# A change to a kernel

A Trainium2 kernel in Tile. Each change is traced through the code before it is run; then its result is given, and at the end why.

## The inputs

From the reference program:

~~~python
D_MODEL = 1024
BATCH = 1
SEQ = 1024
DEPTH = 1
CHUNK = 64
Q_BLOCK = 128
HEAD_DIM = 64
FOX_HEADS = 8
DSA_HEADS = 8
IDX_HEADS = 8
IDX_DIM = 32
TOPK_MAX = 256
ROPE_THETA = 500000.0
ROPE_FRACTION = 4
D_FF = 2816
N_SUBLAYERS = 3
NORM_EPS = 1e-6
FOX_WIDTH = FOX_HEADS * HEAD_DIM
DSA_WIDTH = DSA_HEADS * HEAD_DIM
IN_SIZES = (FOX_WIDTH, FOX_WIDTH, FOX_WIDTH, FOX_HEADS, DSA_WIDTH, HEAD_DIM, HEAD_DIM, IDX_HEADS * IDX_DIM, IDX_DIM, IDX_HEADS, D_MODEL, D_MODEL)
D_IN = sum(IN_SIZES)
kernel_name = 'hybrid_fox_dsa_macaron_block'
_drawn_inputs = setup_inputs
def setup_inputs(seed: int = 0) -> dict:
    key = jax.random.key(seed)
    ks = jax.random.split(key, 24)
    L = DEPTH
    def nrm(k, shape, fan_in, gain=1.0):
        return jax.random.normal(k, shape, jnp.float32) * (gain * fan_in ** -0.5)
    x = jax.random.normal(ks[0], (BATCH, SEQ, D_MODEL), jnp.float32)
    c = jax.random.normal(ks[1], (BATCH, D_MODEL), jnp.float32)
    offsets = jax.random.randint(ks[2], (BATCH, 1), 0, 1024) * CHUNK
    positions = (offsets + jnp.arange(SEQ, dtype=jnp.int32)[None, :]).astype(jnp.int32)
    ada_w = nrm(ks[3], (L, D_MODEL, 3 * N_SUBLAYERS * D_MODEL), D_MODEL, 0.5)
    ada_b = 0.02 * jax.random.normal(ks[4], (L, 3 * N_SUBLAYERS * D_MODEL), jnp.float32)
    norm_g = 1.0 + 0.05 * jax.random.normal(ks[5], (L, N_SUBLAYERS, D_MODEL), jnp.float32)
    ffn1_w1 = nrm(ks[6], (L, D_MODEL, D_FF), D_MODEL)
    ffn1_w3 = nrm(ks[7], (L, D_MODEL, D_FF), D_MODEL)
    ffn1_w2 = nrm(ks[8], (L, D_FF, D_MODEL), D_FF)
    w_in = nrm(ks[9], (L, D_MODEL, D_IN), D_MODEL)
    fox_f_bias = 2.0 + 0.1 * jax.random.normal(ks[10], (L, FOX_HEADS), jnp.float32)
    fox_qk_g = 1.0 + 0.05 * jax.random.normal(ks[11], (L, 2, HEAD_DIM), jnp.float32)
    dsa_qk_g = 1.0 + 0.05 * jax.random.normal(ks[12], (L, 2, HEAD_DIM), jnp.float32)
    w_br_fox = nrm(ks[13], (L, FOX_WIDTH, D_MODEL), FOX_WIDTH)
    w_br_dsa = nrm(ks[14], (L, DSA_WIDTH, D_MODEL), DSA_WIDTH)
    w_out = nrm(ks[15], (L, D_MODEL, D_MODEL), D_MODEL)
    ffn2_w1 = nrm(ks[16], (L, D_MODEL, D_FF), D_MODEL)
    ffn2_w3 = nrm(ks[17], (L, D_MODEL, D_FF), D_MODEL)
    ffn2_w2 = nrm(ks[18], (L, D_FF, D_MODEL), D_FF)
    return {'x': x, 'c': c, 'positions': positions, 'ada_w': ada_w, 'ada_b': ada_b,
            'norm_g': norm_g, 'ffn1_w1': ffn1_w1, 'ffn1_w3': ffn1_w3, 'ffn1_w2': ffn1_w2,
            'w_in': w_in, 'fox_f_bias': fox_f_bias, 'fox_qk_g': fox_qk_g, 'dsa_qk_g': dsa_qk_g,
            'w_br_fox': w_br_fox, 'w_br_dsa': w_br_dsa, 'w_out': w_out,
            'ffn2_w1': ffn2_w1, 'ffn2_w3': ffn2_w3, 'ffn2_w2': ffn2_w2}
def setup_inputs(seed=0):
    import zlib
    import numpy as np
    out = dict(_drawn_inputs(seed))
    spreads = {}
    factors = {'ada_b': 3.705, 'norm_g': 4.454, 'fox_f_bias': 64.0, 'fox_qk_g': 8.0, 'dsa_qk_g': 8.0}
    for name, (base, spread) in spreads.items():
        noise = np.random.default_rng([zlib.crc32(name.encode()), seed]).standard_normal(out[name].shape)
        drawn = base * np.exp(spread * noise) if base else spread * noise
        out[name] = jnp.asarray(drawn.astype(out[name].dtype))
    for name, factor in factors.items():
        out[name] = (out[name] * factor).astype(out[name].dtype)
    return out
~~~

## The kernel

This version passes the check below. Parts that the changes do not touch are left out, as marked.

~~~python
from contextlib import ExitStack
import numpy as np
import concourse.bass as bass
import concourse.tile as tile
from concourse import mybir
F32 = mybir.dt.float32
F32R = mybir.dt.float32r
BF16 = mybir.dt.bfloat16
U32 = mybir.dt.uint32
I32 = mybir.dt.int32
U16 = mybir.dt.uint16
AF = mybir.ActivationFunctionType
ALU = mybir.AluOpType
AX = mybir.AxisListType
PSUM = bass.MemoryType.PSUM
DRAM = bass.MemoryType.DRAM
D = 1024
T = 1024
FF = 2816
NF = FF // 128
H = 512
EPS = 1e-6
BIG = 1e30
# ... lines 24 to 31 left out
def split(k, hi, lo, src, act=True):
    nc = k.nc
    if act:
        nc.scalar.activation(hi, src, AF.Copy)
    else:
        nc.vector.tensor_copy(hi, src)
    nc.vector.tensor_sub(lo, src, hi.bitcast(F32))
def mm3(k, out, w_hi, w_lo, m_hi, m_lo, start, stop):
    mm = k.nc.tensor.matmul
    mm(out, w_hi, m_hi, start=start, stop=False)
    mm(out, w_hi, m_lo, start=False, stop=False)
    mm(out, w_lo, m_hi, start=False, stop=stop)
def rsqrt(k, y, v, pool, tag):
    nc = k.nc
    a = pool.tile(list(v.shape), F32, tag=tag, name=tag, bufs=2)
    nc.vector.tensor_scalar(a.bitcast(U32), v.bitcast(U32), 1, None, op0=ALU.logical_shift_right)
    nc.vector.tensor_scalar(y.bitcast(U32), a.bitcast(U32), -1.0, float(0x5F3759DF), op0=ALU.mult, op1=ALU.add)
    for _ in range(3):
# ... lines 50 to 79 stand in the diff
def norm_spread(k, r, ptile):
    rb = ptile()
    for b in range(4):
# ... lines 83 to 97 stand in the diff
            scaled(c + 1)
        t = u[c]
        nc.scalar.activation(t, t, AF.Identity, scale=k.A[:, s * 8 + c:s * 8 + c + 1],
                             bias=k.mod[:, 3 * s * 8 + c:3 * s * 8 + c + 1])
        a, b = k.h_tile(hf), k.h_tile(hf)
# ... lines 103 to 110 stand in the diff
        self.raws = [(p, n) for p, _, n in pools for _ in range(n)]
        self.i = self.j = 0
    def raw(self):
        p, n = self.raws[self.j % len(self.raws)]
        self.j += 1
        return p.tile([128, D], F32, tag="wr", name="wr", bufs=n)
    def pair(self):
        p, n = self.split[self.i % len(self.split)]
        self.i += 1
        return tuple(p.tile([128, D], F32R, tag=t, name=t, bufs=n) for t in ("wh", "wl"))
def load_w(k, src, n):
    nc = k.nc
    raw = k.w.raw()
    nc.sync.dma_start(raw[:, :n], src)
    hi, lo = k.w.pair()
    nc.scalar.activation(hi[:, :n], raw[:, :n], AF.Copy)
    k.lo_eng.tensor_sub(lo[:, :n], raw[:, :n], hi[:, :n].bitcast(F32))
    return hi, lo
def t512(k, dt=F32, name="t", home="c"):
    p, tag, n = k.homes[home]
    return p.tile([128, H], dt, tag=tag, name=name, bufs=n)
class Halves:
    def __init__(self, k, pool, halves, engines):
        self.k, self.pool, self.halves, self.engines, self.n = k, pool, halves, engines, 0
    def split(self, src):
        nc = self.k.nc
        hi, lo = (self.pool.tile([128, H], F32R, tag=t, name=t, bufs=self.halves) for t in ("wh", "wl"))
        nc.scalar.activation(hi, src, AF.Copy)
        self.engines[self.n % len(self.engines)].tensor_sub(lo, src, hi.bitcast(F32))
        self.n += 1
        return hi, lo
    def raw(self, src, i, home="c", name="wr"):
# ... lines 143 to 152 stand in the diff
def proj_t(k, ps, w, hf):
    hi, lo = w
    for c in range(8):
        cs = slice(c * 128, c * 128 + 128)
        mm3(k, ps, hi[:, cs], lo[:, cs], k.hh[hf][c], k.hl[hf][c], c == 0, c == 7)
        yield
def load_group(k, src, n):
    return [load_w(k, src[i], 2 * n) for i in range(4)]
# ... lines 161 to 168 stand in the diff
def sview(ps, w):
    n, m = chunks(w)
# ... lines 171 to 218 left out
    x1 = x[:, :, :, 0:half]
# ... lines 220 to 228 left out
NA = 432
O_IK, O_DK, O_DV, O_IW, O_FF = 256, 288, 352, 416, 424
def group_a(k, w, tk, dst, ptile):
    ps = ptile()
    proj_n(k, ps[:, :NA], w, NA, tk)
    k.nc.scalar.activation(dst, ps[:, :NA], AF.Copy)
# ... lines 235 to 238 left out
    nc.vector.tensor_reduce(v, sq, axis=AX.X, op=ALU.add)
# ... lines 240 to 253 left out
    sq = tmp.tile([128, T], F32, tag="ir", name="dksq", bufs=2)[:, 0:512]
# ... lines 255 to 280 left out
    for hf in range(2):
# ... lines 282 to 302 left out
    for hf in range(2):
# ... lines 304 to 307 left out
    for h0 in (0, 2, 4, 6):
# ... lines 309 to 343 left out
    f = lambda nm: tmp.tile([128, 6], F32, name="tk" + nm, bufs=1)
# ... lines 345 to 352 left out
        lo, hi = s16[:, :, 0], s16[:, :, 1]
        hs[qb], ls[qb] = (tmp.tile([128, n], U16, name=f"tk{x}{qb}") for x in "hl")
        a = tmp.tile([128, T], U16, tag="tka", name="tka", bufs=1)[:, :n]
        nc.vector.tensor_scalar(a, hi, 32768.0, 65535.0, op0=ALU.is_ge, op1=ALU.mult)
# ... lines 357 to 390 left out
    ku, kl, m = (tmp.tile([128, 6], U32, name="tk" + x, bufs=1) for x in ("ku", "kl", "m"))
# ... lines 392 to 403 left out
        e, y = (tmp.tile([128, T], BF16, tag="tk" + x, name="tk" + x, bufs=1)[:, :w] for x in "ey")
# ... lines 405 to 410 left out
        nc.vector.tensor_scalar(y, s, t, BIG, op0=ALU.is_lt, op1=ALU.mult)
# ... lines 412 to 417 left out
def group(k, src, n, ptile, wide, done, weight=1.9):
    if not wide:
        w = load_group(k, src, n)
        for tk in range(8):
# ... lines 422 to 427 left out
    ps = []
    for i in range(4):
        hi, lo = next(src)
        for tk in range(8):
# ... lines 432 to 443 left out
def squares(k, tmp, v, t, tk):
    sq = tmp.tile([128, 512], F32, tag="fsq", name="fsq", bufs=1)
    k.nc.scalar.activation(sq.rearrange("p (a b) -> p a b", a=2), t[:, tk - 1:tk + 1, 0:256], AF.Square)
    k.nc.vector.tensor_reduce(v[:, tk - 1:tk + 1, :], sq.rearrange("p (a b c) -> p a b c", a=2, b=4), axis=AX.X,
                              op=ALU.add)
def fox_group(k, p, tmp, src, pr, ptile, wide=False):
# ... lines 450 to 452 left out
    def done(tk, ps):
        nc.scalar.activation(t[:, tk, :], ps[:, :384], AF.Copy)
        if tk % 2:
            later(k, 1, lambda: squares(k, tmp, v, t, tk))
# ... lines 457 to 464 left out
    def done(tk, ps):
        nc.scalar.activation(t[:, tk, :], ps[:, :256], AF.Copy)
        if tk % 2:
            later(k, 1, lambda: squares(k, tmp, v, t, tk))
# ... lines 469 to 477 left out
def later(k, n, fn):
    k.tails.append((k.now + n, fn))
# ... lines 480 to 486 left out
    def __init__(self, k, parts, n):
        self.k, self.parts, self.q, self.n = k, list(parts), [], n
        self.fill(n)
# ... lines 490 to 497 left out
def gates(k, ws, hf, tmp, ptile, fine=1):
# ... lines 499 to 502 left out
        ps = ptile()
# ... lines 504 to 508 left out
        nc.scalar.activation(t, ps, AF.Tanh, scale=0.5)
        later(k, 2, lambda b=b, t=t: nc.sync.dma_start(k.d_gate[b, :, hf * H:hf * H + H], t))
# ... lines 511 to 522 left out
    for hf in range(2):
# ... lines 524 to 526 left out
        sl = slice(hf * H, hf * H + H)
# ... lines 528 to 543 left out
    for hf in range(2):
# ... lines 545 to 547 left out
        sl = slice(hf * H, hf * H + H)
# ... lines 549 to 569 left out
        ps = ps2()
# ... lines 571 to 581 left out
        nc.vector.tensor_tensor_reduce(pview(t, w), sview(ps, w), pview(hd.addend(qb), w), op0=ALU.add, op1=ALU.min,
                                       scale=1.0, scalar=3e38, accum_out=mn[:, 0:1])
# ... lines 584 to 591 left out
    py = ps_y()
# ... lines 593 to 602 left out
    last = None
# ... lines 604 to 621 left out
        last = (g, hi, lo)
# ... lines 623 to 629 left out
    t = k.ap0.tile([128, 8, 128], F32, tag="nat", name="nat", bufs=2)
# ... lines 631 to 668 left out
def attention(k, p, kind, npairs, out, ps2, ps_t, ps_y):
    pend = None
    yield from pair_heads(k, p, kind, 0, ps_t, out)
    for pr in range(npairs):
        heads = k.ready
        prep = pair_heads(k, p, kind, pr + 1, ps_t, out) if pr + 1 < npairs else iter(())
        for hi, hd in enumerate(heads):
            for j in range(4):
# ... lines 677 to 679 left out
                pend = (hd, j, hd.pr)
                if hi == 1:
                    for _ in range(2):
                        next(prep, None)
# ... lines 684 to 809 stand in the diff
    def pair(src, home="c"):
        a, b = t512(k, F32R, "h", home), t512(k, F32R, "h", home)
        split(k, a, b, src)
# ... lines 813 to 825 left out
    t3 = []
    def first(c):
        b12, b22, b11 = x[c][1], x[c + 4][1], x[c][0]
        t, t2 = t512(k, name="t3"), t512(k, name="t2")
        nc.vector.tensor_sub(t, b22, b12)
        t3.append(t)
        nc.vector.tensor_add(t2, b11, t)
        return pair(t2, "h1"), t2
    k.B["t2"], t2 = [], []
    def more(c):
        a, b = first(c)
        k.B["t2"].append(a)
        t2.append(b)
    for c in range(4):
        apply(c)
        apply(c + 4)
        if c:
            more(c - 1)
    more(3)
    yield
    k.B["t3"] = [pair(t, "h1") for t in t3]
    yield
    for c in range(4):
        nc.gpsimd.tensor_sub(x[c][1], x[c][1], x[c][0])
    k.B["t1"] = [pair(x[c][1]) for c in range(4)]
    yield
    for c in range(4):
        nc.vector.tensor_sub(x[c + 4][0], x[c + 4][0], t2[c])
    k.B["t4"] = [pair(x[c + 4][0]) for c in range(4)]
    yield
    k.B["b22"] = [pair(x[c + 4][1]) for c in range(4)]
    yield
OPERANDS = ("b11", "b21", "b22", "t1", "t2", "t3", "t4")
class UpPair:
    def __init__(self, k, i, w13, wq, bank, d_g):
# ... lines 861 to 874 stand in the diff
            sub(self.s2[m], self.a22[m], self.a21[m])
    def sum14(self, eng):
# ... lines 877 to 881 left out
        ps = self.bank()
# ... lines 883 to 886 left out
    def tile(self):
        return t512(self.k, name="z")
# ... lines 889 to 891 left out
    def steps(self):
# ... lines 893 to 911 left out
            result(m, "b11", plus(tile(), product(self.a12[m], "b21"), u[m]))
# ... lines 913 to 917 left out
            v[m] = plus(tile(), product(self.a21[m], "t3"), u[m])
# ... lines 919 to 921 left out
            result(m, "b22", plus(tile(), ps, v[m]))
# ... lines 923 to 927 left out
        for m in range(2):
            result(m, "b12", plus(u[m], product(self.a12[m], "b22"), u[m]))
            if m == 1:
                t = tile()
                nc.vector.tensor_sub(t, g["b22"], g["b12"])
# ... lines 933 to 935 left out
                t2 = tile()
                nc.vector.tensor_add(t2, g["b11"], t)
                store("t2", t2)
                t4 = tile()
                nc.vector.tensor_sub(t4, g["b21"], t2)
# ... lines 941 to 951 stand in the diff
            nc.sync.dma_start(d, t)
    for i, n in order:
        p = pairs[i]
        if n == (8 if i < 2 else 4):
            p.sum14(nc.vector if i < 2 else nc.gpsimd)
        if n == 5 and HEAD - 1 <= i < PAIRS - 1:
# ... lines 958 to 964 stand in the diff
            ahead()
        next(p.run)
        k.up_step += 1
# ... lines 968 to 983 stand in the diff
        i, half = (q, n[0] == "a" and n[1] == "2") if n[2] == "1" else (q + PAIRS, n[1] == "2")
        self.a[n][q] = self.wq.raw(self.w2[i], int(half), self.homes.pop(0), "a")
    def loads(self, upto):
        while self.loaded < min(upto, 7 * PAIRS):
            p, q = divmod(self.loaded, PAIRS)
            for n in (("a11",), ("a12", "a21"), ("a22",), (), (), (), ())[p]:
                self.load_a(n, q)
            t = self.g[p, q] = t512(self.k, name="g")
            self.k.nc.sync.dma_start(t, self.d_g[q, OPERANDS.index(self.ORDER[p][1])])
            for n, m in {0: [(q - 5, 0)] if q >= 5 else [], 2: [(q, 1)], 3: [(4 + q, 1), (4 + q, 0)]}.get(p, []):
                if n < (4 if p < 3 else 8):
                    t = self.x[n][m] = t512(self.k, name="xc")
                    self.x_in(t, n, m)
            self.loaded += 1
# ... lines 998 to 1000 left out
            nc.vector.tensor_sub(a["a11"], a["a11"], a["a21"])
        elif n == "s2":
            t = self.a["s2"][q] = t512(self.k, name="s2")
            nc.vector.tensor_sub(t, a["a22"], a["a11"])
        elif n == "s1":
            nc.vector.tensor_add(a["a21"], a["a21"], a["a22"])
        elif n == "s4":
            nc.vector.tensor_sub(a["a12"], a["a12"], a["s2"])
    def add(self, i, j, d, ps):
        k, db = self.k, 4 * i + d
        t = self.x[db][j]
        k.nc.vector.scalar_tensor_tensor(t, ps, k.G[:, self.s * 8 + db:self.s * 8 + db + 1], t, op0=ALU.mult, op1=ALU.add)
    def out(self, p, d, ps):
        u, add, done, nc = self.u, self.add, self.done, self.k.nc
# ... lines 1015 to 1024 left out
        elif p == 3:
            nc.vector.tensor_add(u[d], ps, u[d])
# ... lines 1027 to 1042 stand in the diff
            ops = []
            def mms(d, q):
                w, m = ops[q]
                c = slice(d * 128, d * 128 + 128)
# ... lines 1047 to 1052 stand in the diff
                w = self.wq.split(self.a[first][q])
                ops.append((w, self.wq.split(self.g.pop((p, q)))))
                if early not in (None, "s2"):
# ... lines 1056 to 1058 left out
                        mms(d, q)
            for d in range(4):
# ... lines 1061 to 1067 stand in the diff
        for pr in range(4):
            a = p.tile([128, T], F32R, tag="yw", name="yh", bufs=16)
            b = p.tile([128, T], F32R, tag="yw", name="yl", bufs=16)
            for hf in range(2):
                sl = slice(hf * H, hf * H + H)
                t = k.h_tile(hf, F32)
                nc.sync.dma_start(t, k.d_y[br][pr][:, sl])
                split(k, a[:, sl], b[:, sl], t)
# ... lines 1076 to 1082 stand in the diff
                for hf in range(2):
                    ps[br, i, hf] = q = pt1()
                    for kb in range(4):
                        sl = slice(hf * H, hf * H + H)
                        a, b = y[br * 4 + kb]
                        mm3(k, q, *part4(w[i], br * 4 + kb), a[:, sl], b[:, sl], kb == 0, kb == 3)
        for i in range(2):
# ... lines 1090 to 1096 stand in the diff
                nc.gpsimd.tensor_add(t[0], t[0], t[1])
                a, b = k.h_tile(hf), k.h_tile(hf)
                split(k, a, b, t[0])
                m[hf][d0 + i] = (a, b)
    return m
def mixer_out(k, m, x, wout, pt1, steps):
    nc = k.nc
    raws = []
# ... lines 1105 to 1111 left out
        hf, d2 = n // 8, n % 8
        w = [k.wq.split(t) for t in raws[n]]
        load(n + 3)
        ps = pt1()
        for db in range(8):
            mm3(k, ps, *part4(w, db), *m[hf][db], db == 0, db == 7)
        xs = x[d2][hf]
# ... lines 1119 to 1123 left out
    at = [0] * len(gens)
# ... lines 1125 to 1129 left out
    for g, _ in gens:
        for _ in g:
            pass
def beside(gen, n, main, total):
    done, sum_ = 0, 0.0
# ... lines 1135 to 1139 left out
    for _ in gen:
        pass
def at(main, gen, steps):
    for i, w in enumerate(main):
        if i in steps:
            next(gen, None)
        yield w
    for _ in gen:
        pass
# ... lines 1149 to 1156 left out
def chain(*gens):
    for g in gens:
        yield from g
def layer(tc, xT, c, pos, ada_w, ada_b, ng, inv, w13a, w2a, w_a, w_f, w_q, w_g, fb, fg, dg, wbr, wout, w13b, w2b, out):
    with ExitStack() as es:
        k = K()
        k.nc = nc = tc.nc
        def pool(stack, name, **kw):
            if kw.get("space") != DRAM:
                kw["reuse_waits"] = "tile"
            return stack.enter_context(tc.tile_pool(name=name, bufs=1, **kw))
        k.c = pool(es, "const")
        h1s = ExitStack()
        hp = [None, pool(h1s, "h1")]
        k.h_tile = lambda hf, dt=F32R: hp[hf].tile([128, H], dt, tag="h", name="h", bufs=16)
        dp = pool(es, "dram", space=DRAM)
        k.ada_w = ada_w
        cst = lambda shape, dt, nm: k.c.tile(shape, dt, name=nm)
        def const_in(shape, nm, src):
            t = cst(shape, F32, nm)
            nc.sync.dma_start(t, src)
            return t
# ... lines 1179 to 1181 left out
        k.ones_col = cst([128, 1], F32, "ones_col")
        nc.vector.memset(k.ones_col, 1.0)
        k.ident = cst([128, 128], F32, "ident")
        k.ident_r = cst([128, 128], F32R, "ident_r")
        k.ident_b = cst([128, 128], BF16, "ident_b")
        k.causal_b = cst([128, 128], BF16, "causal_b")
        k.mod = cst([128, 72], F32, "mod")
        k.A = cst([128, 24], F32, "A")
        k.G = cst([128, 24], F32, "G")
# ... lines 1191 to 1198 stand in the diff
        k.d_dkv = dram([128, 8, 128], "d_dkv")
        k.d_f = dram([8, T], "d_f")
        k.d_qkv = [dram([128, 8, 384], f"d_qkv{i}") for i in range(4)]
        k.d_dq = [dram([128, 8, 128], f"d_dq{i}") for i in range(4)]
# ... lines 1203 to 1258 stand in the diff
                nc.vector.tensor_scalar(k.g_dq, k.g_dq, -0.125, None, op0=ALU.mult)
                g2 = const_in([128, 2], "g2", fg)
                k.g_fk = g2[:, 1:2]
# ... lines 1262 to 1293 stand in the diff
        k.mask = {qb: sp.tile([128, (qb + 1) * 128], BF16, name=f"mk{qb}") for qb in range(2)}
# ... lines 1295 to 1298 left out
        with ExitStack() as ph:
            fp = pool(ph, "fox")
            ip = pool(ph, "idx")
            pp = pool(ph, "ps2", space=PSUM)
# ... lines 1303 to 1332 left out
        with ExitStack() as ph:
# ... lines 1334 to 1338 left out
            py = lambda: pp.tile([128, H], F32, tag="py", name="py", bufs=2)
# ... lines 1340 to 1347 left out
            def dsa():
# ... lines 1349 to 1352 left out
                yield from attention(k, ap, "dsa", 4, k.d_y[1], p2, pt, py)
            weave((chain(attention(k, ap, "fox", 4, k.d_y[0], p2, pt, py), dsa()), 300), (masks(k, mp), 40), (gates(k, ws, 1, ap, py), 144))
# ... lines 1355 to 1361 stand in the diff
            h1s.close()
            hp[1] = pool(ph, "h1b")
            hp[0] = pool(ph, "h0b")
# ... lines 1365 to 1378 stand in the diff
            def keep(j):
# ... lines 1380 to 1388 stand in the diff
                wq.engines = [nc.vector]
            more = lambda hf: next(ops[hf], None)
            mixer_out(k, m, x, wout, bank, {
# ... lines 1392 to 1405 stand in the diff
    w = np.stack([w1, w3]).reshape(2, 8, 128, NF, 128)
    return np.ascontiguousarray(w.transpose(3, 2, 0, 1, 4).reshape(NF, 128, 2, D))
# ... lines 1408 to 1441 left out
def kernel(**inputs):
# ... lines 1443 to 1446 left out
    for name, a in layout(**{n: np.asarray(v) for n, v in inputs.items()}).items():
        arrays[f"in_{name}"] = a
        args.append(nc.dram_tensor(f"in_{name}", a.shape, mybir.dt.from_np(a.dtype), kind="ExternalInput").ap())
    args.append(nc.dram_tensor("out_dram", (8, 128, T), F32, kind="ExternalOutput").ap())
# ... lines 1451 to 1455 left out
~~~

## The check

Each version is built for the chip and then run in the instruction-level simulator with its race detector on. The run must end, and the outputs must be finite and agree with the reference within bounds. A version can fail by a data race, a semaphore race, a deadlock, NaN or inf, wrong values, a read of memory that it has not written, or a refusal by the build. The simulator fills memory that was never written with NaN and refuses most reads of bytes that still belong to an earlier tile. Tile gives a tile its slot at its first write; tiles of one tag take their slots in the order in which the code first writes them, while other ready work may be reordered; a deadlock over slots is found when the kernel is built. The race detector takes semaphore waits and drains, with what follows from them, as order. Queue order serves between TensorE's matmuls and transposes, except in the row-tile case below; on another engine it does not order a compute instruction's write after an earlier compute instruction's read, whatever the distance. It also counts as data races, when nothing orders them, two engines on one PSUM bank and 32-partition quadrant, reads included; two matmuls from different row tiles of one tiling mode into one bank and quadrant; and two Pool instructions in which different Q7 cores both read or both write the same 16 partitions, the cores being counted from each operand's start partition. A wait on an engine's compute instruction covers its earlier compute instructions. Most reads of SBUF or PSUM bytes last written under another tensor's name are refused, padding included.

## Change 1, to the kernel above

~~~diff
--- before.py
+++ after.py
@@ -50,30 +50,28 @@
         nc.vector.scalar_tensor_tensor(a, y, -0.5, y, op0=ALU.mult, op1=ALU.mult)
         nc.vector.tensor_mul(a, a, v)
         nc.vector.scalar_tensor_tensor(y, a, 1.5, y, op0=ALU.add, op1=ALU.mult)
-def sq_tile(pool):
-    return lambda name: pool.tile([128, H], F32, tag=name, name=name, bufs=2)
-def norm_squares(k, hf, tile, x):
-    nc = k.nc
-    sl = slice(hf * H, hf * H + H)
-    acc = tile("nacc")
-    for c in range(8):
-        xs = x[c][hf] if isinstance(x[c], list) else x[c][:, sl]
-        if c == 0:
-            nc.scalar.activation(acc, xs, AF.Square)
-            continue
-        sq = tile("nsq")
-        nc.scalar.activation(sq, xs, AF.Square)
-        nc.gpsimd.tensor_add(acc, acc, sq)
-    return acc
-def norm_stats(k, acc, tmp, ptile):
-    return norm_spread(k, norm_rms(k, acc, tmp, ptile), ptile)
+class SquareSum:
+    def __init__(self, k):
+        self.k, self.acc = k, None
+    def add(self, x):
+        nc = self.k.nc
+        sq = t512(self.k, name="nsq" if self.acc else "nacc")
+        nc.scalar.activation(sq, x, AF.Square)
+        if self.acc:
+            nc.gpsimd.tensor_add(self.acc, self.acc, sq)
+        else:
+            self.acc = sq
 def norm_rms(k, acc, tmp, ptile):
     nc = k.nc
     ps = ptile()
     for b in range(4):
         nc.tensor.matmul(ps[:, b:b + 1], acc[:, b * 128:b * 128 + 128], k.ones_col, start=True, stop=True)
+    return norm_root(k, [ps[:, 0:4]], tmp)
+def norm_root(k, parts, tmp):
     v = tmp.tile([128, 4], F32, tag="nv", name="nv", bufs=2)
-    nc.vector.tensor_scalar(v, ps[:, 0:4], 1.0 / D, EPS, op0=ALU.mult, op1=ALU.add)
+    n = 4 // len(parts)
+    for i, t in enumerate(parts):
+        k.nc.vector.tensor_scalar(v[:, i * n:i * n + n], t, 1.0 / D, EPS, op0=ALU.mult, op1=ALU.add)
     r = tmp.tile([128, 4], F32, tag="nr", name="nr", bufs=2)
     rsqrt(k, r, v, tmp, "na")
     return r
@@ -83,15 +81,14 @@
         k.nc.tensor.matmul(rb[:, b * 128:b * 128 + 128], r[:, b:b + 1].to_broadcast([128, 128]), k.ident,
                            start=True, stop=True)
     return rb
-def norm_apply(k, s, hf, tmp, x, rb, cs=range(8)):
-    nc = k.nc
-    sl = slice(hf * H, hf * H + H)
+def norm_apply(k, s, hf, x, rb, cs=range(8)):
+    nc = k.nc
     if cs[0] == 0:
         k.hh[hf], k.hl[hf] = [], []
     u = {}
     def scaled(c):
-        u[c] = tmp.tile([128, H], F32, tag="nt", name="nt", bufs=3)
-        nc.vector.tensor_mul(u[c], x[c][:, sl], rb)
+        u[c] = t512(k, name="nt")
+        nc.vector.tensor_mul(u[c], x[c][hf], rb)
     scaled(cs[0])
     for c in cs:
         if c + 1 in cs:
@@ -103,8 +100,6 @@
         split(k, a, b, t)
         k.hh[hf].append(a)
         k.hl[hf].append(b)
-def norm(k, s, hf, tmp, x, ptile):
-    norm_apply(k, s, hf, tmp, x, norm_stats(k, norm_squares(k, hf, sq_tile(tmp), x), tmp, ptile))
 class Ring:
     def __init__(self, *pools):
         self.split = [(p, n) for p, n, _ in pools for _ in range(n)]
@@ -143,10 +138,6 @@
         t = t512(self.k, name=name, home=home)
         self.k.nc.sync.dma_start(t, src[:, i * H:i * H + H])
         return t
-    def load_wide(self, pool, bufs, src):
-        t = pool.tile([128, D], F32, tag="wr", name="wr", bufs=bufs)
-        self.k.nc.sync.dma_start(t, src)
-        return [self.split(t[:, i * H:i * H + H]) for i in range(2)]
 def part4(w, c):
     s = slice(c % 4 * 128, c % 4 * 128 + 128)
     return w[c // 4][0][:, s], w[c // 4][1][:, s]
@@ -161,8 +152,9 @@
 def proj_n(k, ps, w, n, tk):
     hf, o = tk // 4, (tk % 4) * 128
     for c in range(8):
-        hi, lo = w[c // 2]
-        cs = slice((c % 2) * n, (c % 2) * n + n)
+        hi, lo = w[c // 2] if len(w) == 4 else w[c]
+        j = c % 2 * n if len(w) == 4 else 0
+        cs = slice(j, j + n)
         mm3(k, ps, k.hh[hf][c][:, o:o + 128], k.hl[hf][c][:, o:o + 128], hi[:, cs], lo[:, cs], c == 0, c == 7)
 def chunks(w):
     return (1, w) if w <= 512 else (2, w // 2)
@@ -684,126 +676,37 @@
         for _ in prep:
             pass
     yield from att_values(k, p, *pend, ps_t, ps_y)
-def mod_sum(k, p, i, bufs=2):
-    nc = k.nc
-    acc = p.tile([128, D], F32, tag="macc", name="macc", bufs=bufs // 2)
+def mod_half(k, i, h, bank, ahead=2):
+    nc = k.nc
+    acc = t512(k, name="macc")
+    raws = []
     for kc in range(8):
-        raw = p.tile([128, D], F32, tag="mraw", name="mraw", bufs=bufs)
-        nc.sync.dma_start(raw, k.ada_w[kc * 128:(kc + 1) * 128, i * D:(i + 1) * D])
+        while len(raws) < min(8, kc + ahead):
+            t = t512(k, name="mraw")
+            n = len(raws)
+            nc.sync.dma_start(t, k.ada_w[n * 128:n * 128 + 128, i * D + h * H:i * D + h * H + H])
+            raws.append(t)
         c = k.cond[:, kc:kc + 1]
         if kc == 0:
-            nc.vector.tensor_scalar(acc, raw, c, None, op0=ALU.mult)
+            nc.vector.tensor_scalar(acc, raws[0], c, None, op0=ALU.mult)
         else:
-            nc.vector.scalar_tensor_tensor(acc, raw, c, acc, op0=ALU.mult, op1=ALU.add)
-        if kc % 4 == 3:
-            yield
-    k.acc[i] = acc
-def mod_cols(k, i, t, b0, n):
-    nc = k.nc
-    for b in range(b0, b0 + n):
-        nc.tensor.matmul(t[:, b:b + 1], k.acc[i][:, b * 128:(b + 1) * 128], k.ones_col, start=True, stop=True)
+            nc.vector.scalar_tensor_tensor(acc, raws[kc], c, acc, op0=ALU.mult, op1=ALU.add)
+        yield
+    t = bank()
+    for b in range(4):
+        nc.tensor.matmul(t[:, b:b + 1], acc[:, b * 128:b * 128 + 128], k.ones_col, start=True, stop=True)
+    mod_done(k, i, t, 4 * h, 4)
+    yield
 def mod_done(k, i, t, b0, n):
     nc = k.nc
     m = k.mod[:, i * 8 + b0:i * 8 + b0 + n]
-    nc.vector.tensor_add(m, t[:, b0:b0 + n], k.ada_b[:, i * 8 + b0:i * 8 + b0 + n])
+    nc.vector.tensor_add(m, t[:, 0:n], k.ada_b[:, i * 8 + b0:i * 8 + b0 + n])
     s, j = i // 3, i % 3
     c8 = slice(s * 8 + b0, s * 8 + b0 + n)
     if j == 1:
         nc.vector.scalar_tensor_tensor(k.A[:, c8], m, 1.0, k.ng[:, c8], op0=ALU.add, op1=ALU.mult)
     elif j == 2:
         nc.vector.tensor_scalar(k.G[:, c8], m, 0.5, None, op0=ALU.mult)
-def mod_vec(k, p, i, ps):
-    yield from mod_sum(k, p, i)
-    t = ps()
-    mod_cols(k, i, t, 0, 8)
-    mod_done(k, i, t, 0, 8)
-    yield
-def ffn(k, s, x, w13, w2, p, ps_a, ps_o, extra, done, first=None, last=False):
-    nc = k.nc
-    tiles = {0: first} if first else {}
-    def up(fb, hf):
-        if fb not in tiles:
-            tiles[fb] = (load_w(k, w13[fb, :, 0], D), load_w(k, w13[fb, :, 1], D))
-        w1, w3 = tiles[fb]
-        pa = ps_a()
-        list(proj_t(k, pa, w1, hf))
-        pb = ps_a()
-        list(proj_t(k, pb, w3, hf))
-        si = p.tile([128, H], F32, tag="si", name="si", bufs=2)
-        nc.scalar.activation(si, pa, AF.Silu)
-        nc.vector.tensor_mul(si, si, pb)
-        gh = p.tile([128, H], F32R, tag="gh", name="gh", bufs=6)
-        gl = p.tile([128, H], F32R, tag="gl", name="gl", bufs=6)
-        split(k, gh, gl, si)
-        return gh, gl
-    def part(w, db):
-        t = w if len(w) == 1 else w[db // 4:db // 4 + 1]
-        o = db * 128 if len(w) == 1 else db % 4 * 128
-        return t[0][:, o:o + 128]
-    def down(grp, order):
-        for db, hf in order:
-            po = ps_o()
-            for j, (g, w) in enumerate(grp):
-                mm3(k, po, part(w[0], db), part(w[1], db), *g[hf], j == 0, j == len(grp) - 1)
-            xs = x[db][:, hf * H:hf * H + H]
-            nc.vector.scalar_tensor_tensor(xs, po, k.G[:, s * 8 + db:s * 8 + db + 1], xs, op0=ALU.mult, op1=ALU.add)
-    one = lambda w: ([w[0]], [w[1]])
-    def spare(i, src):
-        raw = k.w.raw()
-        nc.sync.dma_start(raw, src)
-        big = lambda tag, bufs: [p.tile([128, D], F32R, tag=tag, name="ws", bufs=bufs)]
-        if i == 0:
-            hi, lo = big("mraw", 2), big("mraw", 2)
-        else:
-            hi = big("macc", 1)
-            lo = [p.tile([128, H], F32R, tag="gl", name="ws", bufs=6) for _ in range(2)]
-        nc.scalar.activation(hi[0], raw, AF.Copy)
-        for n, t in enumerate(lo):
-            c = slice(n * D // len(lo), (n + 1) * D // len(lo))
-            nc.vector.tensor_sub(t, raw[:, c], hi[0][:, c].bitcast(F32))
-        return hi, lo
-    both = [(db, h) for db in range(8) for h in range(2)]
-    pend = None
-    for f0 in range(0, NF - 2, 2):
-        g = {}
-        order = [(0, 0), (1, 0), (0, 1), (1, 1)] if f0 == 0 else [(0, 0), (0, 1), (1, 0), (1, 1)]
-        grp = []
-        for n, (i, hf) in enumerate(order):
-            g[i, hf] = up(f0 + i, hf)
-            if n == 1 and pend:
-                down(pend, both)
-                pend = None
-            if hf == 1:
-                grp.append(((g[i, 0], g[i, 1]), one(load_w(k, w2[f0 + i], D))))
-            next(extra, None)
-        pend = grp
-    w = [None, None]
-    if last:
-        g = {}
-        for i in range(2):
-            for hf in range(2):
-                g[i, hf] = up(NF - 2 + i, hf)
-            w[i] = one(load_w(k, w2[NF - 2 + i], D))
-            if pend:
-                down(pend, both)
-                pend = None
-        for hf in range(2):
-            down([((g[i, 0], g[i, 1]), w[i]) for i in range(2)], [(db, hf) for db in range(8)])
-            done(hf)
-        return
-    for hf in range(2):
-        grp = []
-        for i in range(2):
-            fb = NF - 2 + i
-            tiles[fb] = (load_w(k, w13[fb, :, 0], D), load_w(k, w13[fb, :, 1], D))
-            gi = up(fb, hf)
-            if pend:
-                down(pend, both)
-                pend = None
-            w[i] = w[i] or spare(i, w2[fb])
-            grp.append(((gi, gi), w[i]))
-        down(grp, [(db, hf) for db in range(8)])
-        done(hf)
 PAIRS = NF // 2
 def operands(k, s, hf, x, rb):
     nc = k.nc
@@ -861,14 +764,15 @@
         self.k, self.i, self.w13, self.wq, self.bank, self.d_g = k, i, w13, wq, bank, d_g
         self.a11, self.a21, self.a12, self.a22, self.s2 = ([None, None] for _ in range(5))
         self.run = self.steps()
-    def load1(self, home="g"):
+    def load1(self, home="g", halves=(0, 1)):
         for m in range(2):
-            self.a11[m], self.a12[m] = (self.wq.raw(self.w13[self.i, :, m], h, home) for h in range(2))
+            for h in halves:
+                (self.a11, self.a12)[h][m] = self.wq.raw(self.w13[self.i, :, m], h, home)
     def load2(self):
         for m in range(2):
             self.a21[m], self.a22[m] = (self.wq.raw(self.w13[self.i + PAIRS, :, m], h) for h in range(2))
-    def sum32(self):
-        sub = self.k.nc.gpsimd.tensor_sub
+    def sum32(self, eng):
+        sub = eng.tensor_sub
         for m in range(2):
             sub(self.a21[m], self.a11[m], self.a21[m])
             self.s2[m] = t512(self.k, name="s2")
@@ -941,11 +845,10 @@
                 store("t4", t4)
             yield
 HEAD = 3
-def up_all(k, pairs, steps, ahead):
+def up_all(k, pairs, order, steps, ahead, extra=None):
     nc = k.nc
     k.stores, k.up_step = [], 0
-    order = [(i, n) for i in range(HEAD) for n in range(4)] + [(i, n) for i in range(HEAD) for n in range(4, 14)] + \
-        [(i, n) for i in range(HEAD, PAIRS) for n in range(14)]
+    order = order + [(i, n) for i in range(HEAD) for n in range(4, 14)] + [(i, n) for i in range(HEAD, PAIRS) for n in range(14)]
     def stores(last):
         while k.stores and (last or k.stores[0][0] <= k.up_step):
             _, d, t = k.stores.pop(0)
@@ -958,7 +861,7 @@
             pairs[i + 1].load1()
         if n == 9 and i < PAIRS - 1:
             pairs[i + 1].load2()
-            pairs[i + 1].sum32()
+            pairs[i + 1].sum32(nc.gpsimd)
         if (i, n) == (1, 4):
             p.wq.engines = [nc.vector, nc.gpsimd]
         if (i, n) == (PAIRS - 1, 8):
@@ -968,16 +871,20 @@
         stores(False)
         for f in steps.get(k.up_step, ()):
             f()
+        if extra and n >= 4:
+            next(extra, None)
+    for _ in extra or ():
+        pass
     stores(True)
 class Down:
-    ORDER = (("a11", "b11", None), ("a12", "b21", "s3"), ("s2", "t2", "s2"), ("a11", "t3", "s1"), ("a21", "t1", "s4"),
-             ("a12", "b22", None), ("a22", "t4", None))
+    ORDER = (("a11", "b11", None), ("a12", "b21", "s3"), ("s2", "t2", "s2"), ("a11", "t3", "s1"), ("a22", "t4", "s4"),
+             ("a21", "t1", None), ("a12", "b22", None))
     LEAD = 6
-    def __init__(self, k, s, w2, wq, bank, d_g, x_in, done):
+    def __init__(self, k, s, w2, wq, bank, d_g, homes, x_in, done):
         self.k, self.s, self.w2, self.wq, self.bank, self.d_g, self.done = k, s, w2, wq, bank, d_g, done
         self.a = {n: [None] * PAIRS for n in ("a11", "a12", "a21", "a22", "s2")}
         self.g, self.u, self.loaded = {}, {}, 0
-        self.homes = ["h0"] * 16 + ["h1"] * 16 + ["g"] * 8 + ["c"] * 4
+        self.homes = list(homes)
         self.x = [[None] * 2 for _ in range(8)]
         self.x_in = x_in
     def load_a(self, n, q):
@@ -1027,16 +934,16 @@
             add(1, 1, d, u[d])
             add(1, 0, d, u[d])
         elif p == 4:
+            add(1, 0, d, ps)
+            done(self.x[4 + d][0], 4 + d, 0)
+        elif p == 5:
             add(0, 1, d, ps)
             add(1, 1, d, ps)
             done(self.x[4 + d][1], 4 + d, 1)
-        elif p == 5:
+        else:
             add(0, 1, d, ps)
             done(self.x[d][1], d, 1)
-        else:
-            add(1, 0, d, ps)
-            done(self.x[4 + d][0], 4 + d, 0)
-    def run(self):
+    def run(self, steps={}):
         k = self.k
         for p, (first, _, early) in enumerate(self.ORDER):
             ps = [self.bank() for _ in range(4)]
@@ -1047,6 +954,8 @@
                 mm3(k, ps[d], w[0][:, c], w[1][:, c], *m, q == 0, q == PAIRS - 1)
             together = PAIRS - 3 if p == 6 else PAIRS
             for q in range(PAIRS):
+                for f in steps.get((p, q), ()):
+                    f()
                 self.loads(p * PAIRS + q + 1 + self.LEAD)
                 if early == "s2":
                     self.sum("s2", q)
@@ -1061,7 +970,7 @@
                 for q in range(together, PAIRS):
                     mms(d, q)
                 self.out(p, d, ps[d])
-def branches(k, p, raws, gates, wbr, pt1):
+def branches(k, p, wbr, pt1):
     nc = k.nc
     y = []
     for br in range(2):
@@ -1076,7 +985,8 @@
             y.append((a, b))
     m = [[None] * 8, [None] * 8]
     for d0 in range(0, 8, 2):
-        w = [k.wq.load_wide(raws, 6, wbr[d0 + i]) for i in range(2)]
+        raws = [[k.wq.raw(wbr[d0 + i], j, "g") for j in range(2)] for i in range(2)]
+        w = [[k.wq.split(t) for t in r] for r in raws]
         ps = {}
         for br in range(2):
             for i in range(2):
@@ -1090,7 +1000,7 @@
             for hf in range(2):
                 t = []
                 for br in range(2):
-                    g = gates()
+                    g = p.tile([128, H], F32, tag="gr", name="gr", bufs=8)
                     nc.sync.dma_start(g, k.d_gate[br * 8 + d0 + i, :, hf * H:hf * H + H])
                     nc.vector.scalar_tensor_tensor(g, g, 1.0, ps[br, i, hf], op0=ALU.add, op1=ALU.mult)
                     t.append(g)
@@ -1191,8 +1101,7 @@
         k.hh, k.hl = [None] * 2, [None] * 2
         k.pz_i = 0
         k.tails, k.now = [], 0
-        k.lo_eng = nc.vector
-        k.acc = {}
+        k.lo_eng = nc.gpsimd
         dram = lambda shape, nm: dp.tile(shape, F32, name=nm)
         d_x = dram([8, 128, T], "d_x")
         k.d_na = dram([4, 128, NA], "d_na")
@@ -1203,56 +1112,66 @@
         k.d_gate = dram([16, 128, T], "d_gate")
         k.d_y = [[dram([128, T], f"d_y{b}{i}") for i in range(4)] for b in range(2)]
         s1, s2 = ExitStack(), ExitStack()
-        w2 = pool(s2, "w2", side="right")
         hp[0] = pool(s1, "h0", side="right")
-        k.w = Ring((pool(s1, "w1", side="right"), 3, 1), (w2, 2, 2))
+        d_g = [dram([PAIRS, 7, 128, H], f"d_g{i}") for i in range(2)]
         with ExitStack() as ph:
-            xp = pool(ph, "x1")
-            nt = pool(ph, "n1")
+            k.wq = wq = Halves(k, pool(ph, "w0", side="right"), 8, [nc.vector, nc.gpsimd])
+            rp = pool(ph, "rms0", side="right")
+            k.homes = {"h0": (hp[0], "h", 16), "h1": (hp[1], "h", 16), "c": (pool(ph, "common0"), "t", 52)}
+            k.homes["g"] = k.homes["c"]
             pp = pool(ph, "ps1", space=PSUM)
-            ps_a = lambda: pp.tile([128, H], F32, tag="a", name="a", bufs=4)
-            ps_o = lambda: pp.tile([128, H], F32, tag="o", name="o", bufs=4)
-            x = [xp.tile([128, T], F32, name=f"x{i}") for i in range(8)]
-            def load_x(hf):
+            bank = lambda: pp.tile([128, H], F32, tag="b", name="b", bufs=8)
+            on, cm = (t512(k, name="on")[:, 0:128] for _ in range(2))
+            nc.gpsimd.memset(on, 1.0)
+            nc.gpsimd.affine_select(k.ident, on, pattern=[[-1, 128]], compare_op=ALU.is_equal, fill=0.0, base=0,
+                                    channel_multiplier=1)
+            nc.vector.tensor_copy(k.ident_r, k.ident)
+            nc.vector.tensor_copy(k.ident_b, k.ident)
+            nc.gpsimd.memset(cm, 0.0)
+            nc.gpsimd.affine_select(cm, cm, pattern=[[-1, 128]], compare_op=ALU.is_ge, fill=BIG, base=0,
+                                    channel_multiplier=1)
+            nc.vector.tensor_copy(k.causal_b, cm)
+            x = [[None] * 2 for _ in range(8)]
+            rms, ops = [None, None], [None, None]
+            def load_x(t, i, j):
+                nc.sync.dma_start(t, xT[i, :, j * H:j * H + H])
+            def squares(j):
+                ps = [bank() for _ in range(4)]
                 for i in range(8):
-                    nc.sync.dma_start(x[i][:, hf * H:hf * H + H], xT[i, :, hf * H:hf * H + H])
-            with tc.tile_pool(name="setup", bufs=1) as st:
-                on = st.tile([128, 128], F32, name="on")
-                nc.gpsimd.memset(on, 1.0)
-                nc.gpsimd.affine_select(k.ident, on, pattern=[[-1, 128]], compare_op=ALU.is_equal, fill=0.0, base=0,
-                                        channel_multiplier=1)
-                nc.vector.tensor_copy(k.ident_r, k.ident)
-                nc.vector.tensor_copy(k.ident_b, k.ident)
-                cm = st.tile([128, 128], F32, name="cm")
-                nc.gpsimd.memset(cm, 0.0)
-                nc.gpsimd.affine_select(cm, cm, pattern=[[-1, 128]], compare_op=ALU.is_ge, fill=BIG, base=0,
-                                        channel_multiplier=1)
-                nc.vector.tensor_copy(k.causal_b, cm)
-            with ExitStack() as early, tc.manual_schedule():
-                ep = pool(early, "early")
-                load_x(0)
-                k.ada_b = const_in([128, 72], "ada_b", ada_b)
-                k.ng = const_in([128, 24], "ng", ng)
-                sq = norm_squares(k, 0, sq_tile(nt), x)
-                w0 = (load_w(k, w13a[0, :, 0], D), load_w(k, w13a[0, :, 1], D))
-                list(mod_sum(k, ep, 0, 6))
-                t = [ps_a(), ps_a(), ps_a()]
-                rb = norm_stats(k, sq, nt, ps_o)
-                mod_cols(k, 0, t[0], 0, 8)
-                list(mod_sum(k, ep, 1, 6))
-                load_x(1)
-                mod_done(k, 0, t[0], 0, 8)
-                for i, b0 in enumerate((0, 4)):
-                    mod_cols(k, 1, t[1 + i], b0, 4)
-                mod_done(k, 1, t[1], 0, 4)
-                norm_apply(k, 0, 0, nt, x, rb, range(4))
-                mod_done(k, 1, t[2], 4, 4)
-                sq = norm_squares(k, 1, sq_tile(nt), x)
-                norm_apply(k, 0, 0, nt, x, rb, range(4, 8))
-                norm_apply(k, 0, 1, nt, x, norm_stats(k, sq, nt, ps_o))
-            p = pool(ph, "f1")
+                    sq = t512(k, name="nsq")
+                    nc.scalar.activation(sq, x[i][j], AF.Square)
+                    for b in range(4):
+                        nc.tensor.matmul(ps[b][:, 0:1], sq[:, b * 128:b * 128 + 128], k.ones_col, start=i == 0, stop=i == 7)
+                rms[j] = norm_root(k, [t[:, 0:1] for t in ps], rp)
+            def start_x(j):
+                for i in range(8):
+                    x[i][j] = t512(k, name="x")
+                    load_x(x[i][j], i, j)
+            def spread(j):
+                ops[j] = operands(k, 0, j, x, norm_spread(k, rms[j], bank))
+            more = lambda j: next(ops[j], None)
+            pairs = [UpPair(k, i, w13a, wq, bank, d_g[0]) for i in range(PAIRS)]
+            start_x(0)
+            k.ada_b = const_in([128, 72], "ada_b", ada_b)
+            k.ng = const_in([128, 24], "ng", ng)
+            squares(0)
+            for i in (1, 0):
+                list(mod_half(k, i, 0, bank, 8))
+            spread(0)
+            more(0)
+            for i in range(HEAD):
+                pairs[i].load1("c", (0,))
+            def second():
+                for i in (1, 0):
+                    list(mod_half(k, i, 1, bank, 8))
+                more(0)
+                for i in range(HEAD):
+                    pairs[i].load1("c", (1,))
+                start_x(1)
+                pairs[0].load2()
             def later():
-                yield from mod_vec(k, p, 2, ps_o)
+                yield from mod_half(k, 2, 0, bank)
+                yield from mod_half(k, 2, 1, bank)
                 k.fbias = const_in([128, 8], "fbias", fb[None, :].to_broadcast([128, 8]))
                 k.g_dk = const_in([128, 64], "g_dk", dg[1:2, :].to_broadcast([128, 64]))
                 k.g_dq = const_in([128, 64], "g_dq", dg[0:1, :].to_broadcast([128, 64]))
@@ -1262,32 +1181,52 @@
                 nc.vector.tensor_scalar(g2[:, 0:1], g2[:, 0:1], -0.125, None, op0=ALU.mult)
                 k.g_fq = g2[:, 0:1]
                 it = const_in([128, 12], "inv", inv)
+                yield
                 with tc.tile_pool(name="rt", bufs=1) as st:
                     rope_tables(k, pos, st, it)
-                for i in range(3, 9):
-                    yield from mod_vec(k, p, i, ps_o)
-            def done(hf):
-                sl = slice(hf * H, hf * H + H)
-                for i in range(8):
-                    nc.sync.dma_start(d_x[i, :, sl], x[i][:, sl])
-                if hf == 0:
-                    norm(k, 1, 0, nt, x, ps_o)
-                    return
-                k.wa = load_group(k, w_a, NA)
-                sq = norm_squares(k, 1, sq_tile(nt), x)
-                def first(tk):
-                    t = p.tile([128, H], F32, tag="gh", name="nat", bufs=6)
-                    group_a(k, k.wa, tk, t[:, :NA], ps_a)
-                    nc.sync.dma_start(k.d_na[tk], t[:, :NA])
-                first(0)
-                first(1)
-                rb = norm_stats(k, sq, nt, ps_o)
-                first(2)
-                first(3)
-                norm_apply(k, 1, 1, nt, x, rb)
-            ex = later()
-            ffn(k, 0, x, w13a, w2a, p, ps_a, ps_o, ex, done, first=w0)
-        k.lo_eng = nc.gpsimd
+                for i in range(3, 8):
+                    for h in range(2):
+                        yield from mod_half(k, i, h, bank)
+            next1 = lambda: more(1)
+            sq = [SquareSum(k), SquareSum(k)]
+            wa = []
+            def done(t, i, j):
+                nc.sync.dma_start(d_x[i, :, j * H:j * H + H], t)
+                sq[j].add(t)
+            def stats(j):
+                rms[j] = norm_rms(k, sq[j].acc, rp, bank)
+            def h0(cs):
+                if cs[0] == 0:
+                    rms[0] = norm_spread(k, rms[0], bank)
+                norm_apply(k, 1, 0, down.x, rms[0], cs)
+            def load_wa(c):
+                t = t512(k, name="war")[:, 0:NA]
+                nc.sync.dma_start(t, w_a[c // 2][:, c % 2 * NA:c % 2 * NA + NA])
+                hi, lo = (t512(k, F32R, "wa")[:, 0:NA] for _ in range(2))
+                split(k, hi, lo, t)
+                wa.append((hi, lo))
+            down = Down(k, 0, w2a, wq, bank, d_g[0], ["h0"] * 11 + ["h1"] * 16 + ["c"] * 6 + ["h0"] * 5 + ["c"] * 6, load_x, done)
+            up_all(k, pairs, [(i, n) for m in (0, 2) for i in range(HEAD) for n in (m, m + 1)],
+                   {6: [second, lambda: squares(1)], 8: [lambda: spread(1)], 9: [next1], 10: [lambda: pairs[0].sum32(nc.vector)], 14: [next1], 16: [next1],
+                    18: [next1], 20: [next1]}, lambda: down.loads(down.LEAD), later())
+            wq.engines = [nc.vector]
+            steps = {(5, 1): [lambda: stats(0)], (5, 4): [lambda: h0(range(4))], (5, 7): [lambda: h0(range(4, 8))]}
+            steps.update({(6, c): [lambda c=c: load_wa(c)] for c in range(8)})
+            down.run(steps)
+            def first(tk):
+                t = t512(k, name="nat")
+                group_a(k, wa, tk, t[:, :NA], bank)
+                nc.sync.dma_start(k.d_na[tk], t[:, :NA])
+            first(0)
+            first(1)
+            stats(1)
+            first(2)
+            rb = norm_spread(k, rms[1], bank)
+            first(3)
+            norm_apply(k, 1, 1, down.x, rb)
+        w2 = pool(s2, "w2")
+        k.w = Ring((pool(s1, "w1", side="right"), 3, 1), (w2, 2, 2))
+        k.wa = load_group(k, w_a, NA)
         s3 = ExitStack()
         sp = pool(s3, "s")
         k.s = {qb: sp.tile([128, (qb + 1) * 128], F32, name=f"s{qb}") for qb in range(2, 8)}
@@ -1355,7 +1294,6 @@
         s3.close()
         s2.close()
         d_x2 = dram([8, 2, 128, H], "d_x2")
-        d_g = dram([PAIRS, 7, 128, H], "d_g")
         pp = pool(es, "ps5", space=PSUM)
         bank = lambda: pp.tile([128, H], F32, tag="b", name="b", bufs=8)
         with ExitStack() as ph:
@@ -1365,14 +1303,14 @@
             gp = pool(ph, "g", side="right")
             k.wq = wq = Halves(k, pool(ph, "w3", side="right"), 8, [nc.vector, nc.gpsimd])
             rp = pool(ph, "rms", side="right")
-            k.homes = {"h0": (hp[0], "h", 16), "h1": (hp[1], "h", 16), "g": (gp, "g", 8)}
+            k.homes = {"h0": (hp[0], "h", 16), "h1": (hp[1], "h", 16), "g": (gp, "g", 12)}
             with ExitStack() as ph2:
-                m = branches(k, pool(ph2, "br"), pool(ph2, "w3r", side="right"), lambda: t512(k, name="gr", home="g"), wbr, bank)
-            k.homes["c"] = (pool(ph, "common", side="right"), "t", 45)
+                m = branches(k, pool(ph2, "br"), wbr, bank)
+            k.homes["c"] = (pool(ph, "common", side="right"), "t", 41)
             x = [[t512(k, name="xb") for _ in range(2)] for _ in range(8)]
-            sq, rms = [None, None], [None, None]
+            sq, rms = [SquareSum(k), SquareSum(k)], [None, None]
             ops = [None, None]
-            pairs = [UpPair(k, i, w13b, wq, bank, d_g) for i in range(PAIRS)]
+            pairs = [UpPair(k, i, w13b, wq, bank, d_g[1]) for i in range(PAIRS)]
             def load_x(j):
                 for i in range(8):
                     nc.sync.dma_start(x[i][j], d_x[i, :, j * H:j * H + H])
@@ -1380,9 +1318,10 @@
                 for i in range(8):
                     nc.sync.dma_start(d_x2[i, j], x[i][j])
             def squares(hf):
-                sq[hf] = norm_squares(k, hf, lambda name: t512(k, name=name), x)
+                for i in range(8):
+                    sq[hf].add(x[i][hf])
             def stats(hf):
-                rms[hf] = norm_rms(k, sq[hf], rp, bank)
+                rms[hf] = norm_rms(k, sq[hf].acc, rp, bank)
             def spread(hf):
                 ops[hf] = operands(k, 2, hf, x, norm_spread(k, rms[hf], bank))
             def of_dve():
@@ -1392,14 +1331,16 @@
                 0: [lambda: load_x(0)], 3: [lambda: load_x(1)], 8: [lambda: squares(0)], 9: [lambda: stats(0)],
                 10: [lambda: keep(0), lambda: spread(0)],
                 11: [lambda: more(0), pairs[0].load1], 12: [lambda: more(0), pairs[0].load2],
-                13: [pairs[1].load1, pairs[0].sum32], 14: [lambda: pairs[2].load1("c"), of_dve]})
+                13: [pairs[1].load1, lambda: pairs[0].sum32(nc.gpsimd)], 14: [lambda: pairs[2].load1("c"), of_dve]})
             keep(1)
             squares(1)
             next1 = lambda: more(1)
-            down = Down(k, 2, w2b, wq, bank, d_g, lambda t, i, j: nc.sync.dma_start(t, d_x2[i, j]),
+            down = Down(k, 2, w2b, wq, bank, d_g[1], ["h0"] * 16 + ["h1"] * 16 + ["g"] * 12, lambda t, i, j: nc.sync.dma_start(t, d_x2[i, j]),
                         lambda t, i, j: nc.sync.dma_start(out[i, :, j * H:j * H + H], t))
-            up_all(k, pairs, {1: [lambda: stats(1)], 3: [lambda: spread(1)], 4: [next1], 12: [next1],
-                              14: [next1], 16: [next1], 18: [next1]}, lambda: down.loads(down.LEAD))
+            last = chain(mod_half(k, 8, 0, bank), mod_half(k, 8, 1, bank))
+            up_all(k, pairs, [(i, n) for i in range(HEAD) for n in range(4)],
+                   {1: [lambda: stats(1)], 3: [lambda: spread(1)], 4: [next1], 12: [next1], 14: [next1], 16: [next1],
+                    18: [next1]}, lambda: down.loads(down.LEAD), at(iter([None] * 40), last, range(20, 40)))
             wq.engines = [nc.vector]
             down.run()
 def _up(w1, w3):
~~~

### Trace

1. The hunks in order.
- `SquareSum` replaces `norm_squares`; `norm_root` is split off and writes `nv` in parts.
- `norm_apply` takes `nt` from `t512` (home "c") and reads `x[c][hf]`. `norm` and `load_wide` are removed.
- `proj_n` accepts eight weight pairs.
- `mod_half` replaces `mod_sum`, `mod_cols` and `mod_vec`; `mod_done` reads `t[:, 0:n]`. `ffn` is removed.
- `load1` gains `halves`, `sum32` an engine, `up_all` an `order` and `extra`.
- `Down.ORDER` rotates products 4 to 6; `homes` and `steps` become arguments.
- `branches` loads into home "g" (12 slots); gates get tag "gr", 8 slots.
- `layer`: FFN1 runs through `UpPair` and `Down` with tag "t" (52 slots), PSUM tag "b" (8 banks) and `d_g[0]`. `w2` and `w1` open later. In FFN2 "t" shrinks to 41 and mod vector 8 moves there.

2. `self.acc` as a truth value. `"nsq" if self.acc else "nacc"` and `if self.acc:` test `None` on the first call and a tile on the second. Tile's truth value is not printed; no verdict rests on it.

3. PSUM groups. The new `squares` gives each column sum its own `bank()` tile, with `start=i == 0, stop=i == 7`. The Trainium skill, PSUM, states that a matmul with `start` clears the written-bits of its whole bank on the quadrants it writes, so these four open groups, which each have their own `start` and write the same partitions, need four banks, and they have them. In `mod_half` each column is one `start=True, stop=True` matmul; data of earlier columns stays. For h=1, columns 0 to 3 go to `k.mod[:, i*8+4:i*8+8]`, consistent with `t[:, 0:n]`.

4. Is `k.mod` written before it is read? `spread(0)` and `more(0)` follow only the h=0 halves of vectors 1 and 0, so chunks 0 to 3 have `A` and bias. The first stage of `operands` is left out. The loop applies c and c+4 together for half 1, by which time `second` (step 6) has written h=1. For half 0 `second` writes h=1 before its `more(0)`. The order puts n=0,1 of three pairs (6 steps) before `second`, and n=2,3 after it, matching `load1("c", (0,))` and `load1("c", (1,))`. `k.cond` is read in `mod_half`; its write is not among the printed lines of either version, and lines 1179 to 1181 are left out.

5. Does `extra` finish in time? It advances for n>=4: 3×10 + 8×10 = 110 calls. `later()` yields 18 (vector 2) + 1 + 5×2×9 = 109, and `for _ in extra or ()` drains any rest. `k.G` for s=0 and vectors 3, 4 precede `down.run`. In FFN2 `at(..., range(20, 40))` gives 20 calls for 18 yields, so `G[:, 16:24]` is written before `Down.add`.

6. The reorder of `Down`. In-place sums: s3 overwrites `a11` (during p=1), s2 makes a new tile (p=2), s1 overwrites `a21` (p=3), s4 overwrites `a12`. The lines ending `if early not in (None, "s2")` run the sum after the split of that q. New p=4 uses `a22` unmodified and runs s4; p=5 uses `a21`; p=6 uses `a12` after s4. The `out` branches move with them: t4 to block (1,0), t1 to (0,1) and (1,1), b22 to (0,1). `done` for `x[4+d][0]` fires at p=4, for `[4+d][1]` at p=5, for `[d][1]` at p=6, each after its last add. `done` for `x[d][0]` lies in lines 1015 to 1024, left out, at p of 3 or less. So `sq[0]` is complete by `(5, 1)` and `sq[1]` by `stats(1)`.

7. Are the homes free for the `a` tiles? 44 loads: 11 `a11`, 22 `a12`/`a21`, 11 `a22`. The list gives `a11` "h0"×11; then "h1"×16 and "c"×6; `a22` gets "h0"×5 and "c"×6. Total 11+16+6+5+6 = 44. At `(5, 4)` and `(5, 7)` `norm_apply` takes 16 `h_tile(0)` slots. `a11` is last read at p=3 and `a22` at p=4, so all of "h0" is released. "h1" holds `a12`/`a21` until p=6, and `norm_apply(k, 1, 1, ...)` comes after `down.run`. No cycle there. In FFN2, 16+16+12 = 44 with "g" at 12.

8. PSUM slots in `down.run`. p=5 holds four banks; `stats(0)` takes one, and `rms[0] = norm_spread(...)` holds one until `(5, 7)`. That is six of eight. In `up_all` step 6 `squares(1)` takes four more briefly; its readers depend only on `x[i][1]` and `sq` tiles, which leads to step 9.

9. Tag "t" at step 6, 52 slots. The 16 tiles of home "c" operands, if `b11` and `b21` live there, are hidden in lines 813 to 825. Long-lived: `a11` 6, `a12` 6, `x[..][1]` 8, `load2` 4, `x[..][0]` up to 8. Sum 32, plus up to 16 operand tiles, plus `u` and result tiles of three pairs. The FFN2 phase ran three head pairs with 45+8 = 53 slots of "c" and "g", and keeps 41+12 = 53. Here `k.homes["g"] = k.homes["c"]` gives 52, and `mod_half` adds 3 live tiles during `extra` (9 with `ahead=8`, but those in `second` are released before `load1` and `start_x(1)` need them). The peak cannot be formed from the printed lines; this stays open as a possible slot deadlock.

10. Tag "t" during `down.run`. At p=2 to 3: 12 `a` tiles, 11 `s2`, about 7 `g`, up to 16 `x`, `u` 4: 50, plus `nacc` and `nsq`: 52. The `x` loads of p=3 come with the look-ahead late in p=2, while `s2` persists to p=4 and `a22` "c" tiles to p=4. `nsq` is released by a GpSimd add that needs no further slot, and the `g` look-ahead only stalls. At p=6: 8 raw plus 16 `wa`, with `s2`, `a22` and `x[..][0]` gone. Tight, yet no cycle is shown.

11. SBUF in phase 1. `h0` and `h1` 32 KiB each, `w0` 2×8×2 = 32 KiB, `common0` 52×2 = 104 KiB: 200 KiB = 204,800 bytes. The FFN2 phase has 32+32+32+24+82 = 202 KiB, the same as 32+32+32+16+90 before. The Trainium skill, SBUF — State Buffer, gives about 208 KiB usable. Phase 1 has 2 KiB more room, but pool `rt` opens inside it, and `rope_tables` is not printed. The constants visible (`ident` 512, `ident_r` 512, two bf16 256 each, `mod` 288, `ada_b` 288, `g_dk`, `g_dq` 256 each, small others) come to about 3.2 KiB, leaving under 5 KiB for `rt` and hidden constants. The total cannot be completed.

12. `branches` space: y 64 KiB, `gr` 16, `g` 24, h 64, `w3` 32 = 200 KiB, against 64+24+16+64+32 = 200 before. Four raw tiles per trip fit 12 slots.

13. New operands. `load_wa` slices 432 of 512 columns; `proj_n` with `len(w) == 8` uses `w[c]`, columns 0:432, and `w_a[c // 2]` at `c % 2 * NA`, the old layout. GpSimd ops touch SBUF only. `on` and `cm` are written and read on columns 0:128. `k.wa` is reloaded after the phase for the later tokens. `w2` changes side; `s3.close()` precedes `s2.close()`.

14. Weighing. No printed line forces a failure. The open risks rank: SBUF room for `rt` (build refusal), then the 52-slot tag "t" (slot deadlock at build), then the weight layout for `w13a` and `w2a`, left out. The riskiest new access is `h_tile(0)` reused at `(5, 4)`, closed by `["h0"] * 11 + ... + ["h0"] * 5` holding only `a11` and `a22`, and by `("a22", "t4", "s4")` at p=4. The forecast is a pass, with moderate confidence.

Verdict before the run: it passes the check (chance of passing: 62 in 100).

### Result

The version deadlocked.

~~~text
DeadlockException: Deadlock detected!
Tile a_19835 (needed by I-19836, InstDMACopy from kernel.py::139) is waiting for a slot of tag 'h' of pool 'h0b' (bufs=16); all of that tag's slots are held by h_16092, h_16093, h_16098, h_16099, h_16104, h_16105, h_16110, h_16111, h_16162, h_16163, h_16168, h_16169, h_16174, h_16175, h_16180, h_16181.
Tile a_20176 (needed by I-20177, InstDMACopy from kernel.py::139) is waiting for a slot of tag 'h' of pool 'h1b' (bufs=16); all of that tag's slots are held by h_16500, h_16501, h_16512, h_16513, h_16524, h_16525, h_16532, h_16533, h_16694, h_16695, h_16698, h_16699, h_16702, h_16703, h_16706, h_16707.
Tile wr_18228 (needed by I-18229, InstDMACopy from kernel.py::139) is waiting for a slot of tag 'g' of pool 'g' (bufs=12); all of that tag's slots are held by wr_17237, wr_17239, wr_17241, wr_17243, wr_17585, wr_17587, wr_17589, wr_17591, wr_17918, wr_17920, wr_17922, wr_17924.
Tile s2_17098 (needed by I-17099, InstTensorTensor from kernel.py::779) is waiting for a slot of tag 't' of pool 'common' (bufs=41); all of that tag's slots are held by h_16750, h_16751, h_16754, h_16755, h_16758, h_16759, h_16762, h_16763, h_16809, h_16810, h_16813, h_16814, h_16817, h_16818, h_16821, h_16822, h_16885, h_16886, h_16889, h_16890, h_16893, h_16894, h_16897, h_16898, wr_16278, wr_16280, wr_16282, wr_16284, wr_17089, wr_17091, wr_17093, wr_17095, z_16536, z_16555, z_16595, z_16615, z_16634, z_16674, z_17022, z_17045, z_17085.
If the tiles on a line above must be live at the same time, raise bufs= for their tag or give some of them another tag.
  line 1392, in kernel: with tile.TileContext(nc) as tc:
~~~

## Trying a fix

The fourth line of the message is the root. Of the 41 `t` slots of pool `common`, 24 hold operand halves `h`, 9 hold `z`, 4 hold `wr_17089` to `wr_17095`, likely `pairs[1].load2`, and 4 hold `wr_16278` to `wr_16284`, from `pairs[2].load1("c")`. `s2_17098` in `sum32` finds none; pair 0's later `z` tiles, whose products would free the others, are first written behind it. Change 1 cut `"t"` from 45 to 41 and raised `"g"` from 8 to 12, but left this load in home `"c"`. Step 9 only added the homes together. The waits in `g`, `h0b` and `h1b` follow. The repair can take these four raws out of `"t"`. Home `"g"` has four new slots for them; restoring 45 would add 8 KiB to step 11's 202, above 208.

~~~diff
--- before.py
+++ after.py
@@ -1332,5 +1332,5 @@
                 10: [lambda: keep(0), lambda: spread(0)],
                 11: [lambda: more(0), pairs[0].load1], 12: [lambda: more(0), pairs[0].load2],
-                13: [pairs[1].load1, lambda: pairs[0].sum32(nc.gpsimd)], 14: [lambda: pairs[2].load1("c"), of_dve]})
+                13: [pairs[1].load1, lambda: pairs[0].sum32(nc.gpsimd)], 14: [pairs[2].load1, of_dve]})
             keep(1)
             squares(1)
~~~

Three head pairs fill exactly 12 `g` slots, and `t` again has the 41 that the old 45 left beside these raws. SBUF is unchanged. `mod_half` adds three live tiles to `t`, but only from call 20, at pair 2, when the head `z` tiles of pairs 0 and 1 should be gone. Hidden `mixer_out` loads may share `g`; their splits need no later `g` tile. A fault behind the deadlock remains possible, yet a pass is likely. Chance of passing: 82 in 100.

The patched version passed the check.

The run confirms that this one-line hunk alone clears all four waits of the message, though the patched version was not run on a chip. It cures the fault for the check and gives up nothing of the change. The try named the wrong pairs. The `b22` operands `h_16885` to `h_16898` are made at step 18, after pair 1's `load2` at `(0, 9)`, so `wr_17089` to `wr_17095` are `pairs[2].load2` at `(1, 9)`, and `s2_17098` is pair 2's. Pair 0 has no step left behind it; the later steps that cannot get their tiles are those of pairs 1 and 2. Which `z` tiles they write is in left-out lines, as is the home of the loads in `mixer_out`; the pass does not settle either. No other printed line needs mending.

## Why change 1 failed

The rule is the message's: tiles of one tag that must be live together cannot exceed that tag's `bufs`, and a free slot of another tag does not serve them. `load1` loads 2×2 tiles, so three head pairs need 12. Before the change, 8 lay in "g" and 4 in "c", where 45 slots held them and left 41 for other tiles. The build finds the deadlock.

On a chip. The build stops while the instructions are being ordered, so no program exists and nothing reaches a chip.

The trace in hindsight. Step 9 went wrong: "three head pairs with 45+8 = 53 slots of "c" and "g", and keeps 41+12 = 53". It assumed that an equal sum means equal room, but slots are counted per tag. The diff prints `"t", 41`, `"g", 12` and the retained `pairs[2].load1("c")` close together. Step 7 checked the FFN2 homes only for `Down`, and step 14 did not rank FFN2's 't' at all.

Step 9 also guesses "up to 16" operand tiles of 't' from `b11` and `b21`, and the trace never counts the operands that the printed code does put there. The `pair` calls for `t1`, `t4` and `b22` keep the default home "c", so they take 3×4×2 = 24 tiles, the number of `h` tiles in the message's line for FFN2's 't'.

The risks that step 14 did rank were no fault: the room for `rt`, the 52 slots of FFN1's 't' and the weight layout stand unchanged in the patched version, and it passes.

To carry over. When a change moves slots from one tag to another at a constant total, list every allocation with its `home` argument and check that the tiles moved with the slots. Count the peak of live tiles per tag, not over the sum of the tags.
